# Hybrid layer: modulated projections, gated scan, latent attention, gated feed-forward

A Trainium2 kernel in Tile, and a series of changes to it. Each change is traced through the code, then its result is given.

The kernel normalises and modulates 1280 tokens. It projects them through hi and lo float32r halves on TensorE, runs a gated scan branch and an eight-head attention branch, and ends with an output projection and a gated feed-forward block. Working tiles rotate through tags: `L` with 30 slots, `W` with 5 and `R` with 12 in SBUF, and per-phase PSUM pools such as `ps3` with four `"s"` slots. The attention loop stands inside `tc.manual_schedule()` and runs `NT + 7` trips. Trip `i` issues the scores of tile `i`, the rest of the exponentials of tile `i - 1`, the transposes of tile `i - 2` and half the value products of the tile pair that holds tile `i - 4`, while `prep_steps` readies the next head. Tile's tracked reads and writes place the semaphores, and a slot passes on when its tile's last accessor is done.

## The inputs

The reference program's inputs, by name, type and shape:

~~~text
x: float32 [1, 1024, 1024]
c: float32 [1, 1024]
ctx: float32 [1, 256, 1024]
c_ctx: float32 [1024]
w_mod: float32 [1, 1024, 6144]
b_mod: float32 [1, 6144]
g_pre_mix: float32 [1, 1024]
g_post_mix: float32 [1, 1024]
g_pre_ffn: float32 [1, 1024]
g_post_ffn: float32 [1, 1024]
w_in: float32 [1, 1024, 1440]
lru_conv_w: float32 [1, 4, 512]
lru_conv_b: float32 [1, 512]
lru_w_a: float32 [1, 2, 8, 64, 64]
lru_b_a: float32 [1, 2, 512]
lru_w_x: float32 [1, 2, 8, 64, 64]
lru_b_x: float32 [1, 2, 512]
lru_lambda: float32 [1, 2, 512]
mla_g_q: float32 [1, 256]
mla_w_uq: float32 [1, 256, 768]
mla_g_kv: float32 [1, 128]
mla_w_ukv: float32 [1, 128, 1024]
w_out: float32 [1, 1024, 1024]
ffn_w_up: float32 [1, 1024, 5632]
ffn_conv_w: float32 [1, 3, 5632]
ffn_conv_b: float32 [1, 5632]
ffn_w_down: float32 [1, 2816, 1024]
~~~

## The kernel

This version passes the check below. Parts that the changes do not touch are left out, as marked.

~~~python
from contextlib import ExitStack
import concourse.bass as bass
import concourse.tile as tile
from concourse import mybir
from concourse._compat import with_exitstack
F32 = mybir.dt.float32
F32R = mybir.dt.float32r
AF = mybir.ActivationFunctionType
ALU = mybir.AluOpType
AX = mybir.AxisListType
PSUM = bass.MemoryType.PSUM
D = 1024
SEQ = 1024
CTX = 256
NTOK = SEQ + CTX
KC = 8
HEADS = 8
FF = 2816
EPS = 1e-6
TOKW = 416
_OFF = {}
_n = 0
# ... lines 23 to 26 left out
NPK = _n
@with_exitstack
def hybrid_layer_kernel(ctx: ExitStack, tc: tile.TileContext, A, out, dump=None):
    nc = tc.nc
    V, S, G, T = nc.vector, nc.scalar, nc.gpsimd, nc.tensor
    cst = ctx.enter_context(tc.tile_pool(name="cst", bufs=1))
    sp_ = ctx.enter_context(tc.tile_pool(name="sp", bufs=4))
    lp = ctx.enter_context(tc.tile_pool(name="lp", bufs=30))
    wp = ctx.enter_context(tc.tile_pool(name="wp", bufs=5))
    rp_ctx = ExitStack()
    rp = rp_ctx.enter_context(tc.tile_pool(name="rp", bufs=12, reuse_waits="tile"))
    cnt = [0]
    def L(dt=F32, shape=(128, 1024)):
        cnt[0] += 1
        return lp.tile(list(shape), dt, tag="L", name=f"l{cnt[0]}")
    def W(dt=F32, shape=(128, 1024)):
        cnt[0] += 1
        return wp.tile(list(shape), dt, tag="W", name=f"w{cnt[0]}")
    def R(dt=F32, shape=(128, 1280)):
        cnt[0] += 1
        return rp.tile(list(shape), dt, tag="R", name=f"r{cnt[0]}")
    def C(shape, dt=F32):
        cnt[0] += 1
        return cst.tile(list(shape), dt, name=f"c{cnt[0]}")
    def f(ap):
        return ap.bitcast(F32)
# ... lines 53 to 59 left out
    def lo(e, o, src, hi):
        (V if e == "v" else G).tensor_tensor(o, src, f(hi), ALU.subtract)
# ... lines 62 to 75 left out
    def rstd_of(dst, ss, n, inv):
        cnt[0] += 1
        vt = sp_.tile([128, 2, 10], F32, tag="rs", name=f"rs{cnt[0]}")
# ... lines 79 to 98 left out
    def load_x(i):
        t = xt[i] = W()
        src = A["ctx"][i * 128:(i + 1) * 128, :] if i < 2 else A["x"][(i - 2) * 128:(i - 1) * 128, :]
        return nc.sync.dma_start(out=t, in_=src)
    pe_ctx = ExitStack()
    ps0 = pe_ctx.enter_context(tc.tile_pool(name="ps0", bufs=1, space=PSUM, reuse_waits="tile"))
# ... lines 105 to 115 left out
    def h_squares(g):
        for i in (2 * g, 2 * g + 1):
            S.activation(L(), xt[i], AF.Square, accum_out=ss[:, i:i + 1])
    def h_norm(g):
        sl = slice(2 * g, 2 * g + 2)
        rstd_of(rs[:, sl], ss[:, sl], 2, 1.0 / D)
        for i in (2 * g, 2 * g + 1):
            V.tensor_scalar(out=xt[i], in0=xt[i], scalar1=rs[:, i:i + 1], scalar2=None, op0=ALU.mult)
    def h_tr(g):
        px = px_of[g] = ps0.tile([128, 8, 256], F32, tag="px", name=f"px{g}", bufs=1)
        for i in (2 * g, 2 * g + 1):
            for k in range(8):
                T.transpose(px[:, k, (i % 2) * 128:(i % 2) * 128 + 128], xt[i][:, k * 128:(k + 1) * 128], ident)
    def h_mod(g):
        px = px_of[g]
        s = 1 if g == 0 else 0
        tmps = {}
        for kq in range(2):
            if g == 0:
                hhi["c", kq], hlo["c", kq] = L(F32R, (128, 4, 256)), L(F32R, (128, 4, 256))
                tmp = L(F32, (128, 4, 256))
                if kq == 1:
                    h_squares(1)
                for jp in (0, 2):
                    for j in (jp, jp + 1):
                        k = kq * 4 + j
                        S.activation(hhi["c", kq][:, j, :], px[:, k, :], AF.Identity, scale=a1[:, k, s:s + 1],
                                     bias=s1[:, k, s:s + 1])
                    for j in (jp, jp + 1):
                        k = kq * 4 + j
                        V.tensor_scalar(out=tmp[:, j, :], in0=px[:, k, :], scalar1=a1[:, k, s:s + 1],
                                        scalar2=s1[:, k, s:s + 1], op0=ALU.mult, op1=ALU.add)
                    for j in (jp, jp + 1):
                        lo("v", hlo["c", kq][:, j, :], tmp[:, j, :], hhi["c", kq][:, j, :])
                continue
            else:
                half = (g - 1) // 2
                if (g - 1) % 2 == 0:
                    for kp in (2 * kq, 2 * kq + 1):
                        hhi[half, kp], hlo[half, kp] = L(F32R, (128, 2, 512)), L(F32R, (128, 2, 512))
            tmp = tmps[kq] = L(F32, (128, 4, 256))
            for j in range(4):
                k = kq * 4 + j
                if j < 2:
                    S.activation(tmp[:, j, :], px[:, k, :], AF.Identity, scale=a1[:, k, s:s + 1], bias=s1[:, k, s:s + 1])
                else:
                    V.tensor_scalar(out=tmp[:, j, :], in0=px[:, k, :], scalar1=a1[:, k, s:s + 1],
                                    scalar2=s1[:, k, s:s + 1], op0=ALU.mult, op1=ALU.add)
        o = ((g - 1) % 2) * 256
        for kp in range(4 if g else 0):
            src = tmps[kp // 2][:, 2 * (kp % 2):2 * (kp % 2) + 2, :]
            split(src, hhi[half, kp][:, :, o:o + 256], hlo[half, kp][:, :, o:o + 256], "g", "v")
# ... lines 168 to 178 left out
    def mod_rows(b):
        mrow[b] = L(F32, (128, 512))
        S.activation(mrow[b], mm[b], AF.Copy)
        mpt[b] = ps0.tile([128, 4, 128], F32, tag="po", name=f"mt{b}", bufs=2)
# ... lines 183 to 201 left out
    for n, (b, kp) in enumerate(order):
        if kp == 0:
            mm[b] = ps0.tile([128, 512], F32, tag="mm", name=f"mm{b}", bufs=2)
        raw = pend.pop((b, kp))
        hi, lw = L(F32R, (128, 2, 512)), L(F32R, (128, 2, 512))
        split(raw, hi, lw, "a", "v")
        for j in range(2):
            k = kp * 2 + j
            T.matmul(mm[b], cs[:, k, :], hi[:, j, :], start=(k == 0), stop=False)
            T.matmul(mm[b], cs[:, k, :], lw[:, j, :], start=False, stop=(k == 7))
        if kp == 1 and b:
            mod_rows(b - 1)
        if kp == 3 and b:
            mod_sum(b - 1)
        if n == 4:
            h_tr(0)
    split_tok(0)
    split_tok(1)
# ... lines 220 to 230 left out
    split_tok(3)
    h_mod(0)
    h_norm(1)
    ssq = C([128, 10])
# ... lines 235 to 240 left out
    def tok_mm(i, ks):
        t0 = SEQ + i * 128 if i < 2 else (i - 2) * 128
        if i not in po_of:
            po_of[i] = ps0.tile([128, TOKW], F32, tag="po", name=f"po{i}", bufs=2)
        po = po_of[i]
        for k in ks:
            a_hi, a_lo = h_rng(hhi, k, t0, 128), h_rng(hlo, k, t0, 128)
            b_hi, b_lo = wt_hi[k // 2][:, k % 2, :], wt_lo[k // 2][:, k % 2, :]
            T.matmul(po, a_hi, b_hi, start=(k == 0), stop=False)
            T.matmul(po, a_hi, b_lo, start=False, stop=False)
            T.matmul(po, a_lo, b_hi, start=False, stop=(k == 7))
    def tok_out(i):
        if i % 2 == 0:
            tokraw[i // 2] = L(F32, (128, 2, TOKW))
        raw = tokraw[i // 2][:, i % 2, :]
        S.activation(raw, po_of[i], AF.Copy)
        S.activation(junk[:, 0:256], raw[:, 0:256], AF.Square, accum_out=ssq[:, i:i + 1])
        S.activation(junk[:, 256:384], raw[:, 256:384], AF.Square, accum_out=ssk[:, i:i + 1])
    mod2 = C([128, 2, 8])
    rows_bc = {}
    def mod_steps(n, e, page, psum):
        col = (4, 3, 2, 5)[n]
        raws, acc = {}, {}
        def load(k):
            raws[k] = page()
            nc.sync.dma_start(out=raws[k][:, :D], in_=A["w_mod"][k * 128:(k + 1) * 128, col * 1024:(col + 1) * 1024])
        def step(k):
            for j in ((0, 1) if k == 0 else (k + 1,) if k < 7 else ()):
                load(j)
            c = sil[:, 2 * k:2 * k + 1]
            r = raws.pop(k)[:, :D]
            if k == 0:
                acc[0] = r
                (G if e == "g" else V).tensor_scalar(out=r, in0=r, scalar1=c, scalar2=1.0, op0=ALU.mult, op1=ALU.mult)
            elif e == "g":
                G.tensor_scalar(out=r, in0=r, scalar1=c, scalar2=1.0, op0=ALU.mult, op1=ALU.mult)
                G.tensor_tensor(acc[0], acc[0], r, ALU.add)
            else:
                V.scalar_tensor_tensor(out=acc[0], in0=r, scalar=c, in1=acc[0], op0=ALU.mult, op1=ALU.add)
        def end():
            if n >= 2:
                row, gr = page(), page()
                r0 = 2 * (n - 2)
                nc.sync.dma_start(out=row, in_=A["rows"][r0:r0 + 1, :].to_broadcast([128, D]))
                nc.sync.dma_start(out=gr, in_=A["rows"][r0 + 1:r0 + 2, :].to_broadcast([128, D]))
                rows_bc[n - 2] = row
            for a in range(2):
                po = psum()
                cols = slice(a * 512, (a + 1) * 512)
                T.matmul(po, ones, acc[0][:, cols], start=True, stop=True)
                if n < 2:
                    x = acc[0][:, cols].rearrange("p (k n) -> p k n", k=4)
                    V.tensor_tensor(x, po.rearrange("p (k n) -> p k n", k=4), ident[:, None, :].to_broadcast([128, 4, 128]), ALU.mult)
                    V.tensor_reduce(out=mod2[:, n, a * 4:(a + 1) * 4], in_=x, op=ALU.add, axis=AX.X)
                else:
                    V.tensor_tensor(row[:, cols], po, row[:, cols], ALU.add)
                    V.tensor_tensor(row[:, cols], row[:, cols], gr[:, cols], ALU.mult)
        return [lambda k=k: step(k) for k in range(8)] + [end]
    def h_step(g):
        if g < 4:
            h_mod(g + 1)
        if g < 3:
            h_squares(g + 2)
            h_norm(g + 2)
    m0, m1 = (mod_steps(n, "v", R, lambda: ps_small()) for n in (0, 1))
    m01 = [x for st in zip(m0, m1) for x in st]
    done = 0
    for g in range(5):
        if g < 3:
            load_x(2 * g + 4)
            last_x = load_x(2 * g + 5)
        tok_mm(2 * g, range(8))
        tok_out(2 * g)
        if g < 4:
            h_tr(g + 1)
        tok_mm(2 * g + 1, range(8))
        h_step(g)
        tok_out(2 * g + 1)
        for n in ((0,), (1,), (2,), (3,), ())[g]:
            for st in m01[2 * n:2 * n + 2]:
                st()
                done += 1
    tc_ms.close()
    pe_ctx.close()
    pe_ctx = ExitStack()
    ps1 = pe_ctx.enter_context(tc.tile_pool(name="ps1", bufs=2, space=PSUM, reuse_waits="tile"))
    CH3 = ((0, 512), (512, 512), (1024, 256))
    def load_w(src):
        t = W()
        nc.sync.dma_start(out=t, in_=src)
        return t
    def prep_w(raw, eh, el):
        hi, lw = W(F32R), W(F32R)
        split(raw, hi, lw, eh, el)
        return hi, lw
    def proj(w, chunks, name):
        hi, lw = w
        po = ps1.tile([128, 1536], F32, tag="big", name=name, bufs=2)
        for k in range(8):
            wh, wl = hi[:, k * 128:(k + 1) * 128], lw[:, k * 128:(k + 1) * 128]
            for t0, n in chunks:
                T.matmul(po[:, t0:t0 + n], wh, h_rng(hhi, k, t0, n), start=(k == 0), stop=False)
            for t0, n in chunks:
                T.matmul(po[:, t0:t0 + n], wh, h_rng(hlo, k, t0, n), start=False, stop=False)
            for t0, n in chunks:
                T.matmul(po[:, t0:t0 + n], wl, h_rng(hhi, k, t0, n), start=False, stop=(k == 7))
        return po
    nl, sp, z, z2, q = (C([128, 8]) for _ in range(5))
    V.tensor_scalar(out=nl, in0=P("lam"), scalar1=-1.0, scalar2=None, op0=ALU.mult)
    V.tensor_tensor(z, nl, P("lam"), ALU.max)
    S.activation(z, z, AF.Exp, scale=-1.0)
    V.tensor_scalar(out=sp, in0=z, scalar1=2.0, scalar2=None, op0=ALU.add)
# ... lines 353 to 372 left out
    SEG = ((0, SEQ), (SEQ, CTX))
# ... lines 374 to 387 left out
    def gate(m, d, g):
        wh, wl = wg[m][:, 0, d * 2 + g, :], wg[m][:, 1, d * 2 + g, :]
        po = ps1.tile([128, 1536], F32, tag="big", name=f"pg{m}{d}{g}", bufs=2)
# ... lines 391 to 404 left out
    def gates(m):
        return [(gate(m, d, 0), gate(m, d, 1)) for d in range(2)]
# ... lines 407 to 456 left out
        for p in range(5):
            raw = tokraw[p]
            for j in range(2):
                i = 2 * p + j
                V.tensor_scalar(out=raw[:, j, 256:384], in0=raw[:, j, 256:384], scalar1=rsk[:, i:i + 1], scalar2=None, op0=ALU.mult)
                if p:
                    V.tensor_scalar(out=raw[:, j, 0:256], in0=raw[:, j, 0:256], scalar1=rsq[:, i:i + 1], scalar2=None, op0=ALU.mult)
            if p == 0:
                V.tensor_copy(k_[:, 8:10, 64:96], raw[:, :, 384:416])
            else:
                t = 2 * (p - 1)
                rope(k_[:, t:t + 2, 64:96], raw[:, :, 384:416], ropet[:, 0, t:t + 2, :], ropet[:, 1, t:t + 2, :], kt1, kt2)
    ckl_ = []
    def ckv_t():
        hi, lw, cx = L(F32R), L(F32R), L(F32R, (128, 2, 256))
        ckl_.extend((hi, lw, cx))
        for c0, n in ((0, 4), (4, 4), (8, 2)):
            pt = ps1.tile([128, 512], F32, tag="sm", name=f"ck{c0}", bufs=2)
            for i in range(n):
                T.transpose(pt[:, i * 128:(i + 1) * 128], tok_of(c0 + i)[:, 256:384], ident)
            w = n * 128
            o = slice(c0 * 128, c0 * 128 + w)
            h_, l_ = (hi[:, o], lw[:, o]) if c0 < 8 else (cx[:, 0, :], cx[:, 1, :])
            S.activation(h_, pt[:, :w], AF.Copy, scale=P("gkv"))
            V.scalar_tensor_tensor(out=l_, in0=pt[:, :w], scalar=P("gkv"), in1=f(h_), op0=ALU.mult, op1=ALU.subtract)
    def ck(e, a, n):
        return ckl_[e][:, a:a + n] if a < SEQ else ckl_[2][:, e, a - SEQ:a - SEQ + n]
    def ps_small():
        cnt[0] += 1
        return ps1.tile([128, 512], F32, tag="sm", name=f"pm{cnt[0]}", bufs=2)
    order = [0, 1, 2, 4, 3, 5, 6, 7]
    after = {1: 0, 2: 1, 3: 2, 5: 3}
    ws = prep_w(load_w(A["w_fm"][0]), "a", "v")
    raw = load_w(A["w_fm"][1])
    for n, m in enumerate(order):
        po = proj(ws, CH3 if m < 4 else CH3[:2], f"pf{m}")
        if n == 0:
            with tc.issue_after(last_x.ins):
                for st in m01[done:]:
                    st()
        if n < 7:
            ws = prep_w(raw, "g", "v")
            if n < 6:
                raw = load_w(A["w_fm"][order[n + 2]])
        if m < 4:
            load_wg(m)
            conv(m, po)
        else:
            gated(m - 4, po)
        if m in after:
            au = coefs(after[m], gates(after[m]))
            if m == 5:
                tok_norm()
            scans(after[m], au)
        if m == 6:
            ckv_t()
            raw = load_w(A["w_ukv"])
            wkh, wkl = prep_w(raw, "g", "g")
    pe_ctx.close()
    pe_ctx = ExitStack()
    ps2 = pe_ctx.enter_context(tc.tile_pool(name="ps2", bufs=4, space=PSUM, reuse_waits="tile"))
    def PB(shape=(128, 1024)):
        cnt[0] += 1
        return ps2.tile(list(shape), F32, tag="b2", name=f"pb{cnt[0]}", bufs=4)
    wuq = []
    for k in range(2):
        raw = L(F32, (128, 768))
        nc.sync.dma_start(out=raw, in_=A["w_uq"][:, k * 768:(k + 1) * 768])
        h_, l_ = L(F32R, (128, 768)), L(F32R, (128, 768))
        split(raw, h_, l_, "g", "g")
# ... lines 527 to 538 left out
    def values(p):
        pv = PB((128, 2, 512))
        for j in range(2):
            t = (2 * p + j) * 128
            T.matmul(pv[:, j, :], ck(0, t, 128), wkh[:, 512:], start=True, stop=False)
            T.matmul(pv[:, j, :], ck(0, t, 128), wkl[:, 512:], start=False, stop=False)
            T.matmul(pv[:, j, :], ck(1, t, 128), wkh[:, 512:], start=False, stop=True)
        v = vraw[p] = L(F32, (128, 2, 512))
        copy("a" if p % 2 else "v", v, pv)
    kctx = L(F32, (128, 4, 256))
    kraw = {}
    def keys(p):
        pk_, pc = PB(), PB()
        m = slice(p * 128, (p + 1) * 128)
        for a, n in CH3:
            o = pk_[:, a:a + n] if a < SEQ else pc[:, 0:n]
            T.matmul(o, wkh[:, m], ck(0, a, n), start=True, stop=False)
            T.matmul(o, wkh[:, m], ck(1, a, n), start=False, stop=False)
            T.matmul(o, wkl[:, m], ck(0, a, n), start=False, stop=True)
        v = kraw[p] = L()
        copy("v", v, pk_)
        copy("a", kctx[:, p, :], pc[:, 0:256])
# ... lines 561 to 564 left out
    def queries(i):
        if i < 4:
            pq = PB((128, 2, 512))
            pq = [pq[:, n, :] for n in range(2)]
        else:
            pq = [ps3t.tile([128, 512], F32, tag="t", name=f"pq{i}{n}", bufs=3) for n in range(2)]
        t = slice(i * 128, (i + 1) * 128)
        for n in range(2):
            m = slice(n * 384, (n + 1) * 384)
            for k in range(2):
                T.matmul(pq[n][:, 0:384], cqh[k][:, t], wuq[k][0][:, m], start=(k == 0), stop=False)
                T.matmul(pq[n][:, 0:384], cqh[k][:, t], wuq[k][1][:, m], start=False, stop=False)
                T.matmul(pq[n][:, 0:384], cql[k][:, t], wuq[k][0][:, m], start=False, stop=(k == 1))
        q = qr[i] = R(F32, (128, 8, 96))
        for n in range(2):
            S.activation(q.rearrange("p (n h) d -> p n (h d)", n=2)[:, n], pq[n][:, 0:384], AF.Copy, scale=-(96.0 ** -0.5))
        cs_, sn_ = (ropet[:, c, i, None, :].to_broadcast([128, 8, 32]) for c in range(2))
        rope(q[:, :, 64:96], q[:, :, 64:96], cs_, sn_, q1, q2)
    def q_trans(half, h):
        if half == 0:
            qt[h] = L()
        if half:
            e = "o" if h % 2 else "t"
            pt = ps3t.tile([128, 512], F32, tag=e, name=f"qt{h}", bufs=1 if h % 2 else 3)
        else:
            pt = PB()
        for j in range(4):
            T.transpose(pt[0:96, j * 128:(j + 1) * 128], qr[4 * half + j][:, h, :], ident)
        copy("a" if h % 2 else "v", qt[h][0:96, half * 512:(half + 1) * 512], pt[0:96, 0:512])
    KT = [(R(F32R), R(F32R)) for _ in range(2)]
    def k_rope():
        for c0, n in ((0, 8), (8, 2)):
            o, w = c0 * 128, n * 128
            pt = PB()
            for i in range(n):
                T.transpose(pt[0:96, i * 128:(i + 1) * 128], kt[0][:, c0 + i, :], ident)
            for kh, kl in KT:
                S.activation(kh[64:96, o:o + w], pt[64:96, :w], AF.Copy)
                V.tensor_tensor(kl[64:96, o:o + w], pt[64:96, :w], f(kh[64:96, o:o + w]), ALU.subtract)
    QH, VS = {}, {}
    kcx = ropet[0:64, 0].rearrange("p t d -> p (t d)")
    def prep_steps(h):
        kh, kl = KT[h % 2]
        p, r = h // 2, slice(64 * (h % 2), 64 * (h % 2) + 64)
        odd = h % 2 == 1
        src = {}
        def qh(a):
            if a == 0:
                QH[h] = (W(F32R), W(F32R))
            copy("a", QH[h][0][0:96, a:a + 512], qt[h][0:96, a:a + 512])
        def ql(a):
            lo("g", QH[h][1][0:96, a:a + 512], qt[h][0:96, a:a + 512], QH[h][0][0:96, a:a + 512])
        def k_():
            if odd:
                src["k"] = W()
                copy("g", src["k"][0:64, :], kraw[p][r])
                copy("g", kcx, kctx[r, p, :])
        def k_of(a, n):
            if a < SEQ:
                return (src["k"][0:64] if odd else kraw[p][r])[:, a:a + n]
            return kcx if odd else kctx[r, p, :]
        def kh_(a, n):
            copy("a", kh[0:64, a:a + n], k_of(a, n))
        def kl_(a, n):
            lo("g", kl[0:64, a:a + n], k_of(a, n), kh[0:64, a:a + n])
        def v_(ps, e):
            if h not in VS:
                VS[h] = R(F32R, (128, 5, 2, 128))
            for i in ps:
                x = vraw[i][:, :, h * 64:(h + 1) * 64]
                hi, lw = VS[h][:, i, :, 0:64], VS[h][:, i, :, 64:128]
                if e == "a":
                    copy("a", hi, x)
                else:
                    lo("g", lw, x, hi)
        (a0, n0), (a1_, n1), (a2_, n2) = CH3
        return [(lambda: qh(0), k_),
                (lambda: qh(512), lambda: ql(0)),
                (lambda: kh_(a0, n0), lambda: ql(512)),
                (lambda: kh_(a1_, n1), lambda: kl_(a0, n0)),
                (lambda: kh_(a2_, n2), lambda: kl_(a1_, n1)),
                (lambda: v_((0, 1, 2), "a"), lambda: kl_(a2_, n2)),
                (lambda: v_((3, 4), "a"), lambda: v_((0, 1, 2), "g")),
                (lambda: None, lambda: v_((3, 4), "g"))]
    for p in range(5):
        values(p)
    keys(0)
    k_rope()
    st0 = prep_steps(0)
    for n in (2, 3, 4, 5, 6):
        st0[n][0]()
    for n in (3, 4, 5, 6, 7):
        st0[n][1]()
    for i in range(4):
        queries(i)
    for p in range(1, 4):
        keys(p)
    for h in range(8):
        q_trans(0, h)
    st0[0][0]()
    st0[1][1]()
    pe_ctx.close()
    if dump:
        dump("y", [ysum[m] for m in range(4)])
    pe_ctx = ExitStack()
    pe_r = ExitStack()
    ps3 = pe_ctx.enter_context(tc.tile_pool(name="ps3", bufs=4, space=PSUM, side="left", reuse_waits="tile"))
    ps3t = pe_r.enter_context(tc.tile_pool(name="ps3t", bufs=3, space=PSUM, side="right", reuse_waits="tile"))
    NT = 64
    sc, pt_, PH, OT, TP = {}, {}, {}, {}, {}
    ymla = {}
    CK = ((0, 512), (512, 512), (1024, 256))
    UN = ((0, 4), (4, 4), (8, 2))
    stat = C([128, 4, 8])
    def s_mm(i, c):
        h, t = divmod(i, 8)
        a, n = CK[c]
        ps = sc[i, c] = ps3.tile([128, 512], F32, tag="s", name=f"s{i}_{c}", bufs=4)
        q = slice(t * 128, (t + 1) * 128)
        (qh, ql), (kh, kl) = QH[h], KT[h % 2]
        T.matmul(ps[:, :n], qh[0:96, q], kh[0:96, a:a + n], start=True, stop=False)
        T.matmul(ps[:, :n], qh[0:96, q], kl[0:96, a:a + n], start=False, stop=False)
        T.matmul(ps[:, :n], ql[0:96, q], kh[0:96, a:a + n], start=False, stop=True)
    def s_min(i, c):
        V.tensor_reduce(out=stat[:, i % 4, c:c + 1], in_=sc[i, c][:, :CK[c][1]], op=ALU.min, axis=AX.X)
    def smax(i):
        V.tensor_reduce(out=stat[:, i % 4, 3:4], in_=stat[:, i % 4, 0:3], op=ALU.min, axis=AX.X)
    def exps(i, c):
        if c == 0:
            pt_[i] = R()
        a, n = CK[c]
        st = stat[:, i % 4, :]
        S.activation(pt_[i][:, a:a + n], sc.pop((i, c))[:, :n], AF.Exp, scale=-1.0, bias=st[:, 3:4],
                     accum_out=st[:, 4 + c:5 + c])
    def p_sum(i):
        V.tensor_reduce(out=stat[:, i % 4, 7:8], in_=stat[:, i % 4, 4:7], op=ALU.add, axis=AX.X)
    def p_rec(i):
        V.reciprocal(out=stat[:, i % 4, 7:8], in_=stat[:, i % 4, 7:8])
    def norm_p(i):
        p = pt_[i]
        for a, n in ((0, 512), (512, 768)):
            G.tensor_scalar(out=p[:, a:a + n], in0=p[:, a:a + n], scalar1=stat[:, i % 4, 7:8], scalar2=1.0,
                            op0=ALU.mult, op1=ALU.mult)
    def t_mm(i, u):
        c0, n = UN[u]
        ps = TP[i, u] = ps3t.tile([128, 4, 128], F32, tag="t", name=f"t{i}_{u}", bufs=3)
        for c in range(n):
            T.transpose(ps[:, c, :], pt_[i][:, (c0 + c) * 128:(c0 + c + 1) * 128], ident)
    def t_split(i, u):
        j, e = divmod(i, 2)
        n = UN[u][1]
        if (j, u) not in PH:
            if u < 2:
                PH[j, u] = (L(F32R, (128, 4, 256)), L(F32R, (128, 4, 256)))
            else:
                x = R(F32R, (128, 2, 2, 256))
                PH[j, u] = (x[:, 0], x[:, 1])
        hi, lw = (x[:, :, e * 128:(e + 1) * 128] for x in PH[j, u])
        ps = TP.pop((i, u))
        split(ps[:, 0:n, :], hi, lw, "a", "v")
    def pv(j, part):
        h = j // 4
        if part == 0:
            OT[j] = ps3t.tile([128, 256], F32, tag="o", name=f"o{j}", bufs=1)
        for c in range(5 * part, 5 * part + 5):
            u = min(c // 4, 2)
            hi, lw = (x[:, c - UN[u][0], :] for x in PH[j, u])
            v = VS[h][:, c // 2, c % 2, :]
            T.matmul(OT[j], v, hi, start=(c == 0), stop=False)
            T.matmul(OT[j], v, lw, start=False, stop=(c == 9))
    def y_of(j):
        h, q = j // 4, j % 4
        return ymla[h // 2][64 * (h % 2):64 * (h % 2) + 64, q * 256:(q + 1) * 256]
    def y_lo(j):
        if j % 8 == 0:
            ymla[j // 8] = L()
        S.activation(y_of(j), OT[j][64:128], AF.Copy)
    def y_hi(j):
        V.tensor_tensor(y_of(j), OT.pop(j)[0:64], y_of(j), ALU.add)
    wo = {}
    def wo_split(k, e):
        raw = W()
        nc.sync.dma_start(out=raw, in_=A["w_out"][k * 128:(k + 1) * 128, :])
        wo[k] = (L(F32R), L(F32R))
        for a in (0, 512):
            split(raw[:, a:a + 512], wo[k][0][:, a:a + 512], wo[k][1][:, a:a + 512], "a", e)
    def wo_steps():
        ks = ((0,), (), (1,), (2,), (), (3,), (4,), ())
        return [(lambda k=k: [wo_split(x, "g") for x in k], lambda: None) for k in ks]
    with tc.manual_schedule():
        steps = []
        m2 = mod_steps(2, "v", L, lambda: ps4x.tile([128, 1024], F32, tag="px", name="pm2", bufs=2)[:, 0:512])
        for i in range(NT + 7):
            if i >= 65 and len(m2) > 1:
                m2.pop(0)()
            if i < NT and i % 8 == 0:
                steps = prep_steps(i // 8 + 1) if i // 8 + 1 < HEADS else wo_steps()
            todo = [i] if 8 <= i < NT else {2: (0,), 3: (1,), 4: (2,), 5: (3, 4), 6: (5, 6), 7: (7,)}.get(i, ())
            yj = (i - 6) // 2 if i % 2 == 0 and i >= 6 else None
            if i < NT:
                for c in range(3):
                    s_mm(i, c)
            if 1 <= i <= NT:
                exps(i - 1, 1)
            if yj is not None and yj < NT // 2:
                y_lo(yj)
            if i < NT:
                s_min(i, 0)
            if yj is not None and yj < NT // 2:
                y_hi(yj)
            if 3 <= i < NT + 3:
                t_split(i - 3, 2)
            if 1 <= i <= NT:
                exps(i - 1, 2)
            if i < NT:
                s_min(i, 1)
                s_min(i, 2)
            if 1 <= i <= NT:
                p_sum(i - 1)
            if i < NT:
                smax(i)
            if 1 <= i <= NT:
                p_rec(i - 1)
                norm_p(i - 1)
            for n in todo if steps else ():
                for x in steps[n % 8]:
                    x()
            if 2 <= i < NT + 2:
                for u in range(3):
                    t_mm(i - 2, u)
                for u in range(2):
                    t_split(i - 2, u)
            if i < NT:
                exps(i, 0)
            if i < 2:
                queries(4 + 2 * i)
                queries(5 + 2 * i)
            if i == 2:
                for h in range(4):
                    q_trans(1, h)
                st0[1][0]()
                st0[2][1]()
            if i == 3:
                for h in range(4, 8):
                    q_trans(1, h)
            if 4 <= i < NT + 4:
                pv((i - 4) // 2, i % 2)
    pe_ctx.close()
    if dump:
        dump("mla", [ymla[p] for p in range(4)])
    x1_d = ctx.enter_context(tc.tile_pool(name="x1d", bufs=1, space=bass.MemoryType.DRAM)).tile([SEQ, D], F32, name="x1")
    a2 = C([128, 8])
    s2 = C([128, 8])
    V.tensor_tensor(a2, mod2[:, 0, :], P("bmod", 16, 8), ALU.add)
    V.scalar_tensor_tensor(out=a2, in0=a2, scalar=1.0, in1=P("gpf"), op0=ALU.add, op1=ALU.mult)
    V.tensor_tensor(s2, mod2[:, 1, :], P("bmod", 24, 8), ALU.add)
    pe_r.close()
    pe_ctx = ExitStack()
    pe_r = ExitStack()
    ps4 = pe_ctx.enter_context(tc.tile_pool(name="ps4", bufs=2, space=PSUM, side="left", reuse_waits="tile"))
    ps4x = pe_r.enter_context(tc.tile_pool(name="ps4x", bufs=2, space=PSUM, side="right", reuse_waits="tile"))
    ysrc = [ysum[m] for m in range(4)] + [ymla[p] for p in range(4)]
    ssy, rsy, ssx, rsx = (C([128, 8]) for _ in range(4))
    BLK = {}
    def blk_split(name, src, c, eh, el):
        if name not in BLK:
            BLK[name] = [(L(F32R, (128, 2, 512)), L(F32R, (128, 2, 512))) for _ in range(2)]
        for p in range(2):
            split(src[:, 2 * p:2 * p + 2, :], BLK[name][p][0][:, :, c], BLK[name][p][1][:, :, c], eh, el)
    xn = {}
    yhl = {}
    def y_half(hf):
        for k in range(8):
            t = yhl[k] = R(F32R, (128, 2, 512))
            split(ysrc[k][:, hf * 512:(hf + 1) * 512], t[:, 0], t[:, 1], "a", "g" if hf and k % 2 else "v")
    def out_tile(i):
        po = ps4.tile([128, 1024], F32, tag="o", name=f"po{i}", bufs=2)
        t = slice((i % 4) * 128, (i % 4) * 128 + 128)
        for k in range(8):
            yh, yl = yhl[k][:, 0, t], yhl[k][:, 1, t]
            for w, st, en in ((yh, k == 0, False), (yl, False, k == 7)):
                for n in range(2):
                    T.matmul(po[:, n * 512:(n + 1) * 512], w, wo[k][0][:, n * 512:(n + 1) * 512], start=st, stop=en)
                if st or w is yh:
                    for n in range(2):
                        T.matmul(po[:, n * 512:(n + 1) * 512], w, wo[k][1][:, n * 512:(n + 1) * 512], start=False, stop=False)
        return po
# ... lines 852 to 868 left out
    h2_d = ctx.enter_context(tc.tile_pool(name="h2d", bufs=1, space=bass.MemoryType.DRAM)).tile([512, D], F32, name="h2")
    def h2_tr(g):
        px_of2[g] = [ps4x.tile([128, 4, 256], F32, tag="px", name=f"qx{g}{q}", bufs=2) for q in range(2)]
        for i in (2 * g, 2 * g + 1):
            for k in range(8):
                T.transpose(px_of2[g][k // 4][:, k % 4, (i % 2) * 128:(i % 2) * 128 + 128], xn[i][:, k * 128:(k + 1) * 128], ident)
    def h2_rows(g, kq, page, na=2):
        tmp = page(F32, (128, 4, 256))
        for j in range(4):
            k = kq * 4 + j
            src = px_of2[g][kq][:, j, :]
            if j < na:
                S.activation(tmp[:, j, :], src, AF.Identity, scale=a2[:, k:k + 1], bias=s2[:, k:k + 1])
            else:
                V.tensor_scalar(out=tmp[:, j, :], in0=src, scalar1=a2[:, k:k + 1], scalar2=s2[:, k:k + 1],
                                op0=ALU.mult, op1=ALU.add)
        return tmp
    def h2_group(g):
        h2_tr(g)
        c = slice((g % 2) * 256, (g % 2) * 256 + 256)
        for kq in range(2):
            t = h2_rows(g, kq, R)
            nc.sync.dma_start(out=h2_d[(2 * g + kq) * 128:(2 * g + kq + 1) * 128, :].rearrange("p (k n) -> p k n", k=4), in_=t)
            blk_split("B21" if kq else "B11", t, c, "g", "v")
    y_half(0)
    for k in range(5, 8):
        wo_split(k, "g")
    for i in range(8):
        po = out_tile(i)
        if i == 0:
            for st in m2:
                st()
            gt1 = rows_bc[0]
        if i == 3:
            y_half(1)
        sq = resid(i, po)
        if i in (2, 4):
            h2_group(i // 2 - 1)
        if i == 4:
            with tc.issue_after(sq.ins):
                raw0 = load_w(A["w_up"][0]), load_w(A["w_up"][FF // 128])
    rp_ctx.close()
    NP = FF // 128
    fp = ctx.enter_context(tc.tile_pool(name="fp", bufs=15, reuse_waits="tile"))
    pe_ctx.close()
    pe_ctx = ExitStack()
    ps5 = pe_ctx.enter_context(tc.tile_pool(name="ps5", bufs=4, space=PSUM, side="left", reuse_waits="tile"))
    def Fp(dt=F32, shape=(128, 1024)):
        cnt[0] += 1
        return fp.tile(list(shape), dt, tag="F", name=f"f{cnt[0]}")
    ps5r = []
    def bank(left):
        cnt[0] += 1
        left = left or not ps5r
        return (ps5 if left else ps5r[0]).tile([128, 512], F32, tag="ul" if left else "ur", name=f"b{cnt[0]}", bufs=4)
    def load_up(j):
        return load_w(A["w_up"][j]), load_w(A["w_up"][j + NP])
    def up_steps(u, g):
        o = {}
        t = {}
        def two(a, b):
# ... lines 930 to 932 left out
        def hi_a():
            S.activation(two("A11", "A12"), u, AF.Copy)
        def lo_a():
            lo("v", t["A11", "A12"][1], u, t["A11", "A12"][0])
# ... lines 937 to 940 left out
        def lo_22():
            lo("v", t[0][:, rh], g[:, rh], t[0][:, lh])
# ... lines 943 to 947 left out
        def hi_u():
            S.activation(two("S2", "S4"), u, AF.Copy)
        def lo_u():
            lo("v", t["S2", "S4"][1], u, t["S2", "S4"][0])
        def hi_g():
            S.activation(two("S3", "S1"), g, AF.Copy)
        def lo_g():
            lo("v", t["S3", "S1"][1], g, t["S3", "S1"][0])
        return o, dict(hi_a=hi_a, lo_a=lo_a, hi_22=hi_22, lo_22=lo_22, sums=sums, hi_u=hi_u, lo_u=lo_u, hi_g=hi_g, lo_g=lo_g)
    nb = [0]
    def prod(*wb, mid=None):
        nb[0] += 1
        po = bank(nb[0] % 2)
        for w, b in wb:
            if mid and b != wb[0][1]:
                mid()
            for k in range(4):
                wh, wl = (x[:, k * 128:(k + 1) * 128] for x in w)
                bh, bl = (x[:, k % 2, :] for x in BLK[b][k // 2])
                T.matmul(po, wh, bh, start=k == 0 and b == wb[0][1], stop=False)
                T.matmul(po, wh, bl, start=False, stop=False)
                T.matmul(po, wl, bh, start=False, stop=k == 3 and b == wb[-1][1])
        return po
    act_d = ctx.enter_context(tc.tile_pool(name="actd", bufs=1, space=bass.MemoryType.DRAM)).tile([NP * 128, D], F32, name="act")
    lh, rh = slice(0, 512), slice(512, 1024)
    class Pair:
        def __init__(self, j, w=None):
            self.j, self.w, self.b = j, w, {}
# ... lines 976 to 979 left out
        def e1(self):
            self.e = Fp()
            S.activation(self.e[:, lh], self.b.pop(1), AF.Copy)
        def e2(self):
            self.u = Fp()
            V.tensor_tensor(self.u[:, lh], self.b.pop(2), self.e[:, lh], ALU.add)
        def e6(self):
            V.tensor_tensor(self.e[:, lh], self.b.pop(6), self.e[:, lh], ALU.add)
        def e7(self):
            V.tensor_tensor(self.e[:, rh], self.b.pop(7), self.e[:, lh], ALU.add)
        def e5(self):
            self.g = Fp()
            b = self.b.pop(5)
            V.tensor_tensor(self.g[:, rh], b, self.e[:, rh], ALU.add)
            V.tensor_tensor(self.e[:, lh], b, self.e[:, lh], ALU.add)
        def e4(self):
            V.tensor_tensor(self.g[:, lh], self.b.pop(4), self.e[:, rh], ALU.add)
        def e3(self):
            V.tensor_tensor(self.u[:, rh], self.b.pop(3), self.e[:, lh], ALU.add)
        def tap(self, g):
            j = self.j + g * NP
# ... lines 1001 to 1011 left out
        def silu(self):
            S.activation(self.xg, self.xg, AF.Silu)
# ... lines 1014 to 1016 left out
    def cols(g):
        return slice((g % 2) * 256, (g % 2) * 256 + 256)
# ... lines 1019 to 1036 left out
    def t3_sum(g):
        G.tensor_tensor(tm[g, 0], tm[g, 1], tm[g, 0], ALU.subtract)
    def t4_sum(g):
        G.tensor_tensor(tm[g, 2], tm[g, 3], tm[g, 2], ALU.subtract)
# ... lines 1041 to 1047 left out
    def split_dn(j, e, lo_on, page=None):
        page = page or (L if e else Fp)
        t = (wd if e else act)[j] = page(F32R), page(F32R)
        split(raw_dn.pop((j, e)), *t, "a", lo_on)
    def prep_dn(j):
        for e in range(2):
            load_dn(j, e)
            split_dn(j, e, "g" if e else "v")
    with tc.manual_schedule():
# ... lines 1057 to 1067 left out
        c11 = prod((a0["A11"], "B11"), (a0["A12"], "B21"))
        o, st = up_steps(*raw)
        p1 = Pair(1, o)
        o2, st2 = up_steps(*load_up(2))
        st["hi_a"]()
        st["hi_22"]()
        rows(2)
        st["lo_22"]()
        st["lo_a"]()
        S.activation(p0.u[:, lh], c11, AF.Copy)
        c21 = prod((a0["A21"], "B11"), (a0["A22"], "B21"), mid=lambda: h2_tr(3))
        t1_of(2)
        t3_sum(2)
        st["sums"]()
        S.activation(p0.g[:, lh], c21, AF.Copy)
        p1.p(1)
# ... lines 1084 to 1088 left out
        ps5r.append(pe_r.enter_context(tc.tile_pool(name="ps5r", bufs=4, space=PSUM, side="right", reuse_waits="tile")))
        t2_of(2)
        for n in ("hi_g", "lo_g"):
            st[n]()
        t1_of(3)
        for n in ("hi_u", "lo_u"):
            st[n]()
        t2_of(3)
        t3_sum(3)
# ... lines 1098 to 1116 left out
        for j in range(1, NP):
            if j + 1 < NP:
                if j == 1:
                    o, st = o2, {n: st2[n] for n in ("sums", "hi_u", "lo_u", "hi_g", "lo_g")}
                else:
                    o, st = up_steps(*raw)
                if j + 2 < NP:
                    raw = load_up(j + 2)
# ... lines 1125 to 1129 left out
            else:
                o, nxt = None, None
                st = dict(lo_a=lambda: (split_dn(0, 1, "v", L), load_dn(1, 0)), sums=lambda: (split_dn(0, 0, "v", L), load_dn(2, 1)),
                          hi_u=lambda: (split_dn(1, 1, "g", L), load_dn(2, 0)), hi_g=lambda: split_dn(1, 0, "v", L),
                          lo_g=lambda: split_dn(2, 1, "g", L))
            do = lambda n: st.get(n, lambda: None)()
            if j > 1:
                if j > 2:
# ... lines 1138 to 1166 left out
            if j == 1:
                st.pop("hi_u")()
                st.pop("lo_u")()
                last.silu()
            last.gate()
# ... lines 1172 to 1196 left out
    ps6 = ctx.enter_context(tc.tile_pool(name="ps6", bufs=2, space=PSUM, side="left", reuse_waits="tile"))
    ps6r = ctx.enter_context(tc.tile_pool(name="ps6r", bufs=2, space=PSUM, side="right", reuse_waits="tile"))
    def down(js, i, cut=False):
        t = slice(i * 128, (i + 1) * 128)
        for ns in ((0,), (1,)) if cut else ((0, 1),):
            nd[0] += 1
            po = (ps6, ps6r)[nd[0] % 2].tile([128, 1024], F32, tag="d" + "lr"[nd[0] % 2], name=f"d{nd[0]}", bufs=2)
            for q, j in enumerate(js):
                ah, al = act[j]
                for w, v, st, en in ((ah, 0, q == 0, False), (ah, 1, False, False), (al, 0, False, q == len(js) - 1)):
                    for n in ns:
                        T.matmul(po[:, n * 512:(n + 1) * 512], w[:, t], wd[j][v][:, n * 512:(n + 1) * 512], start=st, stop=en)
            c = slice(ns[0] * 512, ns[-1] * 512 + 512)
            if y2[i] is None:
# ... lines 1211 to 1226 left out
    GR = ((0, 1, 2), (3, 4, 5, 6), (7, 8, 9, 10), (11, 12, 13, 14), (15, 16, 17, 18), (19, 20, 21))
    m3 = mod_steps(3, "v", L, lambda: ps6.tile([128, 1024], F32, tag="dl", name="pm3", bufs=2)[:, 0:512])
    m3.reverse()
    for n, js in enumerate(GR):
# ... lines 1231 to 1233 left out
        if n:
            while m3 and len(m3) > 9 - 3 * n:
                m3.pop()()
        if n == 4:
            gt2 = rows_bc[1]
        for i in range(8):
            down(js, i, n == 5 and i == 7)
            if n == 5:
                fin(i)
# ... lines 1243 to 1248 left out
    def fm(v, n):
        return np.ascontiguousarray(v.reshape(n, 128).T)
# ... lines 1251 to 1305 left out
def kernel(**inputs):
# ... lines 1307 to 1311 left out
    aps = {k: nc.dram_tensor(f"in_{k}", v.shape, mybir.dt.from_np(v.dtype), kind="ExternalInput").ap()
           for k, v in arrays.items()}
    o = nc.dram_tensor("out_y", (SEQ, D), F32, kind="ExternalOutput").ap()
# ... lines 1315 to 1319 left out
~~~

## The check

Each version is built for the chip and then run in the instruction-level simulator with its race detector on. The run must end, and the outputs must be finite and agree with the reference within bounds. A version can fail by a data race (a PSUM bank conflict among them), a semaphore race, a deadlock, NaN or inf, wrong values, a read of memory that it has not written, or a refusal by the build. The simulator fills memory that was never written with NaN and refuses most reads of bytes that still belong to an earlier tile. Tile gives a tile its slot at its first write; tiles of one tag take their slots in the order in which the code first writes them, while other ready work may be reordered; a deadlock over slots is found when the kernel is built.

## Change 1, to the kernel above

~~~diff
--- before.py
+++ after.py
@@ -297,29 +297,25 @@
                     V.tensor_tensor(row[:, cols], row[:, cols], gr[:, cols], ALU.mult)
         return [lambda k=k: step(k) for k in range(8)] + [end]
     def h_step(g):
-        if g < 4:
-            h_mod(g + 1)
         if g < 3:
             h_squares(g + 2)
             h_norm(g + 2)
-    m0, m1 = (mod_steps(n, "v", R, lambda: ps_small()) for n in (0, 1))
-    m01 = [x for st in zip(m0, m1) for x in st]
-    done = 0
+        if g < 4:
+            h_tr(g + 1)
+            h_mod(g + 1)
     for g in range(5):
         if g < 3:
             load_x(2 * g + 4)
             last_x = load_x(2 * g + 5)
+        if g:
+            h_step(g)
         tok_mm(2 * g, range(8))
         tok_out(2 * g)
-        if g < 4:
-            h_tr(g + 1)
-        tok_mm(2 * g + 1, range(8))
-        h_step(g)
+        tok_mm(2 * g + 1, range(4))
+        if g == 0:
+            h_step(0)
+        tok_mm(2 * g + 1, range(4, 8))
         tok_out(2 * g + 1)
-        for n in ((0,), (1,), (2,), (3,), ())[g]:
-            for st in m01[2 * n:2 * n + 2]:
-                st()
-                done += 1
     tc_ms.close()
     pe_ctx.close()
     pe_ctx = ExitStack()
@@ -484,6 +480,7 @@
     def ps_small():
         cnt[0] += 1
         return ps1.tile([128, 512], F32, tag="sm", name=f"pm{cnt[0]}", bufs=2)
+    m0, m1 = (mod_steps(n, e, R, ps_small) for n, e in ((0, "v"), (1, "g")))
     order = [0, 1, 2, 4, 3, 5, 6, 7]
     after = {1: 0, 2: 1, 3: 2, 5: 3}
     ws = prep_w(load_w(A["w_fm"][0]), "a", "v")
@@ -492,8 +489,9 @@
         po = proj(ws, CH3 if m < 4 else CH3[:2], f"pf{m}")
         if n == 0:
             with tc.issue_after(last_x.ins):
-                for st in m01[done:]:
-                    st()
+                for st in zip(m0, m1):
+                    st[0]()
+                    st[1]()
         if n < 7:
             ws = prep_w(raw, "g", "v")
             if n < 6:
@@ -753,10 +751,7 @@
         return [(lambda k=k: [wo_split(x, "g") for x in k], lambda: None) for k in ks]
     with tc.manual_schedule():
         steps = []
-        m2 = mod_steps(2, "v", L, lambda: ps4x.tile([128, 1024], F32, tag="px", name="pm2", bufs=2)[:, 0:512])
         for i in range(NT + 7):
-            if i >= 65 and len(m2) > 1:
-                m2.pop(0)()
             if i < NT and i % 8 == 0:
                 steps = prep_steps(i // 8 + 1) if i // 8 + 1 < HEADS else wo_steps()
             todo = [i] if 8 <= i < NT else {2: (0,), 3: (1,), 4: (2,), 5: (3, 4), 6: (5, 6), 7: (7,)}.get(i, ())
@@ -896,7 +891,7 @@
     for i in range(8):
         po = out_tile(i)
         if i == 0:
-            for st in m2:
+            for st in mod_steps(2, "v", L, lambda: ps4x.tile([128, 1024], F32, tag="px", name="pm2", bufs=2)[:, 0:512]):
                 st()
             gt1 = rows_bc[0]
         if i == 3:
~~~

The change runs every step of the first two `mod_steps` lists after the first `proj`, `m1` on `G`, runs `m2` whole at `out_tile(0)`, and moves `h_tr` into a reordered `h_step`. Two things are to be checked: whether the `R` pages of the interleaved `m0` and `m1` get slots without waiting on later work, and whether each `tok_mm` reads `hhi` and `hlo` columns that an earlier `h_mod` wrote.

`step(0)` loads pages 0 and 1, and each `step(k)` for `k` from 1 to 6 loads page `k + 1`. Page 0 stays as `acc[0]` until `end`; every other page has its last use in its own step. A list needs at most three pages together: `acc[0]`, page `k` and page `k + 1`. `zip(m0, m1)` therefore needs six of the 12 `R` slots, and a new page waits only for work that the code issues earlier. `end` takes no page when `n < 2`. `issue_after` points back to `last_x`, traced in trip 2 of the loop above. No page waits on later work.

`tok_mm(0)` and `tok_mm(1)` start at columns 1024 and 1152, which `h_mod(0)` writes before the loop. For `g` from 1 to 4, `tok_mm(2 * g)` and `tok_mm(2 * g + 1)` read the 256 columns from `256 * (g - 1)`. `h_mod(g)` writes exactly these, through `half = (g - 1) // 2` and `o`. It is called by `h_step(g - 1)`, which runs in trip `g - 1`. Every read follows its write, and Tile tracks that dependency.

Verdict: it passes the check.

Result: the version passed the check.

## Change 2, on top of change 1

~~~diff
--- before.py
+++ after.py
@@ -646,7 +646,8 @@
                 (lambda: None, lambda: v_((3, 4), "g"))]
     for p in range(5):
         values(p)
-    keys(0)
+    for p in range(4):
+        keys(p)
     k_rope()
     st0 = prep_steps(0)
     for n in (2, 3, 4, 5, 6):
@@ -655,8 +656,6 @@
         st0[n][1]()
     for i in range(4):
         queries(i)
-    for p in range(1, 4):
-        keys(p)
     for h in range(8):
         q_trans(0, h)
     st0[0][0]()
@@ -754,11 +753,22 @@
         for i in range(NT + 7):
             if i < NT and i % 8 == 0:
                 steps = prep_steps(i // 8 + 1) if i // 8 + 1 < HEADS else wo_steps()
-            todo = [i] if 8 <= i < NT else {2: (0,), 3: (1,), 4: (2,), 5: (3, 4), 6: (5, 6), 7: (7,)}.get(i, ())
+            step = steps[i % 8] if steps and i < NT else None
             yj = (i - 6) // 2 if i % 2 == 0 and i >= 6 else None
             if i < NT:
                 for c in range(3):
                     s_mm(i, c)
+            if i < 2:
+                queries(4 + 2 * i)
+                queries(5 + 2 * i)
+            if i == 2:
+                for h in range(4):
+                    q_trans(1, h)
+                st0[1][0]()
+                st0[2][1]()
+            if i == 3:
+                for h in range(4, 8):
+                    q_trans(1, h)
             if 1 <= i <= NT:
                 exps(i - 1, 1)
             if yj is not None and yj < NT // 2:
@@ -781,9 +791,9 @@
             if 1 <= i <= NT:
                 p_rec(i - 1)
                 norm_p(i - 1)
-            for n in todo if steps else ():
-                for x in steps[n % 8]:
-                    x()
+            if step:
+                step[0]()
+                step[1]()
             if 2 <= i < NT + 2:
                 for u in range(3):
                     t_mm(i - 2, u)
~~~

The change runs all `keys` before `k_rope`, adds a copy of the late `queries`, `q_trans` and `st0` block after `s_mm` while the original stays, and runs `steps[i % 8]` at every `i` below `NT`. Two things are to be checked: whether `qt[1]` columns 512 to 1023 are written before head 1's `qh(512)` reads them, and whether `ropet` still holds the rotation table when the last `queries` reads it, given `kcx`.

Head 1's `qh(512)` is in `steps[1]`, so it now runs at `i` = 1, while `q_trans(1, 1)` writes those columns of `qt[1]` at `i` = 2. Its `k_` runs at `i` = 0 and copies keys into `kcx`, which is `ropet[0:64, 0]`, before `queries(6)` and `queries(7)` read that plane at `i` = 1. Both places are faults, but they show only in a run, and slots are settled when the kernel is built.

Tag `"s"` has four slots. Trip 0 takes three, `s1_0` takes the fourth, and `s1_1` takes the one that `exps(0, 0)` frees. `s_mm(1, 2)` needs the slot of `s0_1`, whose last reader is `exps(0, 1)`.

Under `tc.manual_schedule()` each engine keeps the code's order, and `queries(6)` now stands between these two calls. On ScalarE `exps(0, 1)` is behind the activations of `queries(6)`. They wait for its matmuls, which on TensorE are behind `s_mm(1, 2)`. That matmul waits for `exps(0, 1)`, so the circle is closed.

Verdict: it deadlocks.

Result: the version deadlocked.

~~~text
DeadlockException: Deadlock detected!
Tile s1_2_2477 (needed by I-2478, InstMatmult from kernel.py::682) is waiting for a slot of tag 's' of pool 'ps3' (bufs=4); all of that tag's slots are held by s0_1_2357, s0_2_2361, s1_0_2469, s1_1_2473.
If the tiles on a line above must be live at the same time, raise bufs= for their tag or give some of them another tag.
  line 1320, in kernel: with tile.TileContext(nc) as tc:
~~~

## Change 3, on top of change 1

This one passes the check and is taken as given; a later change starts from it.

~~~diff
--- before.py
+++ after.py
@@ -646,7 +646,8 @@
                 (lambda: None, lambda: v_((3, 4), "g"))]
     for p in range(5):
         values(p)
-    keys(0)
+    for p in range(4):
+        keys(p)
     k_rope()
     st0 = prep_steps(0)
     for n in (2, 3, 4, 5, 6):
~~~

## Change 4, on top of change 3

~~~diff
--- before.py
+++ after.py
@@ -656,8 +656,6 @@
         st0[n][1]()
     for i in range(4):
         queries(i)
-    for p in range(1, 4):
-        keys(p)
     for h in range(8):
         q_trans(0, h)
     st0[0][0]()
@@ -792,17 +790,6 @@
                     t_split(i - 2, u)
             if i < NT:
                 exps(i, 0)
-            if i < 2:
-                queries(4 + 2 * i)
-                queries(5 + 2 * i)
-            if i == 2:
-                for h in range(4):
-                    q_trans(1, h)
-                st0[1][0]()
-                st0[2][1]()
-            if i == 3:
-                for h in range(4, 8):
-                    q_trans(1, h)
             if 4 <= i < NT + 4:
                 pv((i - 4) // 2, i % 2)
     pe_ctx.close()
~~~

The change deletes the second `keys` loop and the block in the main loop that calls `queries` for tiles 4 to 7, `q_trans(1, h)`, `st0[1][0]` and `st0[2][1]`. Two things are to be checked: whether `qt[h]` columns 512 to 1023 are written before `prep_steps` reads them, and whether both `QH[0]` tiles hold columns 512 to 1023 before `s_mm(4, c)` reads them.

`q_trans(0, h)` fills `qt[h][0:96, 0:512]`, and the deleted block held the only calls with `half` equal to 1. Nothing now writes columns 512 to 1023 of any `qt[h]`. `todo` gives step 1 at `i` = 3, where head 1's `qh(512)` copies `qt[1][0:96, 512:1024]`. `lp` has 30 slots and `h_mod` alone writes 30 `L` tiles much earlier, so these bytes still belong to earlier tiles of the tag; in a slot not used before they would never have been written. The read fails there either way.

`st0[0][0]` and `st0[1][1]` fill columns 0 to 511 of the two `QH[0]` tiles; the deleted `st0[1][0]` and `st0[2][1]` were to fill the rest. `s_mm(4, c)` reads columns 512 to 639 of both, which is a second fault.

It is met later. `s4_0` is the thirteenth tile on four slots, so it waits for `exps(2, 2)` to release `s2_2`, and TensorE has `t_mm(1, u)` ahead of it too. On ScalarE `qh(512)` follows `exps(2, 2)` directly.

Verdict: it reads memory that it has not written, or goes out of bounds.

Result: the version read memory that it had not written, or went out of bounds.

~~~text
RuntimeError: Attempt to read data for sbuf tensor l326_2290 (id: 305) accessed memory that's potentially conflicting with
  - l128_642 (line 41, id: 133)
  - l145_872 (line 41, id: 150)
~~~

## Change 5, on top of change 1

~~~diff
--- before.py
+++ after.py
@@ -759,6 +759,17 @@
             if i < NT:
                 for c in range(3):
                     s_mm(i, c)
+            if i < 2:
+                queries(4 + 2 * i)
+                queries(5 + 2 * i)
+            if i == 2:
+                for h in range(4):
+                    q_trans(1, h)
+                st0[1][0]()
+                st0[2][1]()
+            if i == 3:
+                for h in range(4, 8):
+                    q_trans(1, h)
             if 1 <= i <= NT:
                 exps(i - 1, 1)
             if yj is not None and yj < NT // 2:
~~~

The change adds a copy of the `queries`, `q_trans` and `st0` block after `s_mm` and keeps the original, so that work runs twice. Two things are to be checked: whether each added `R` tile and `ps3t` tile of tag `"t"` gets a slot without waiting on later instructions such as `t_split(0, 2)`, and whether rewriting `qt` and `QH[0]` leaves right values for every reader.

A `queries` call takes two of the three `"t"` slots, and its own activations free them. In trip 3 `t0_2` is held until `t_split(0, 2)`, which leaves two slots for the added `q_trans`. Among `R` tiles, four in `KT`, `VS[0]`, `pt_[0]`, and `qr[4]` and `qr[5]` twice make ten of 12, and the added `qr[6]` and `qr[7]` fit. The second run of the block stores the same values from the same sources, since `k_` first changes `kcx` at `i` = 2. Neither place fails on its own count.

What decides is the position of the added block. Tag `"s"` has four slots: trip 0 fills three, `s1_0` the fourth, and `s1_1` the one that `exps(0, 0)` frees. `s_mm(1, 2)` must wait for `exps(0, 1)` to release `s0_1`.

Under `tc.manual_schedule()` engines keep the code's order. On ScalarE `exps(0, 1)` is now behind the activations of the added `queries(6)`. These need matmuls that TensorE holds behind `s_mm(1, 2)`. Each waits for the next, and the build finds the deadlock.

Verdict: it deadlocks.

Result: the version deadlocked.

~~~text
DeadlockException: Deadlock detected!
Tile s1_2_2471 (needed by I-2472, InstMatmult from kernel.py::683) is waiting for a slot of tag 's' of pool 'ps3' (bufs=4); all of that tag's slots are held by s0_1_2357, s0_2_2361, s1_0_2463, s1_1_2467.
If the tiles on a line above must be live at the same time, raise bufs= for their tag or give some of them another tag.
  line 1321, in kernel: with tile.TileContext(nc) as tc:
~~~

## Change 6, on top of change 1

~~~diff
--- before.py
+++ after.py
@@ -750,11 +750,14 @@
         ks = ((0,), (), (1,), (2,), (), (3,), (4,), ())
         return [(lambda k=k: [wo_split(x, "g") for x in k], lambda: None) for k in ks]
     with tc.manual_schedule():
+        for st in prep_steps(0):
+            for x in st:
+                x()
         steps = []
         for i in range(NT + 7):
             if i < NT and i % 8 == 0:
                 steps = prep_steps(i // 8 + 1) if i // 8 + 1 < HEADS else wo_steps()
-            todo = [i] if 8 <= i < NT else {2: (0,), 3: (1,), 4: (2,), 5: (3, 4), 6: (5, 6), 7: (7,)}.get(i, ())
+            step = steps[i % 8] if steps and i < NT else None
             yj = (i - 6) // 2 if i % 2 == 0 and i >= 6 else None
             if i < NT:
                 for c in range(3):
@@ -781,9 +784,9 @@
             if 1 <= i <= NT:
                 p_rec(i - 1)
                 norm_p(i - 1)
-            for n in todo if steps else ():
-                for x in steps[n % 8]:
-                    x()
+            if step:
+                step[0]()
+                step[1]()
             if 2 <= i < NT + 2:
                 for u in range(3):
                     t_mm(i - 2, u)
~~~

The change runs all of `prep_steps(0)` again before the main loop and runs `steps[i % 8]` at every `i` below `NT` instead of the `todo` schedule. Two things are to be checked: whether columns 512 to 1023 of `qt[0]` and `qt[1]` are written before `qh(512)` reads them, and whether `ropet` still holds the rotation table when `queries(4)` to `queries(7)` read it, given `kcx`.

The added loop calls head 0's `qh(512)` before trip 0, and it reads `qt[0][0:96, 512:1024]`. `q_trans(0, 0)` filled columns 0 to 511 only; `q_trans(1, 0)` fills the rest at `i` = 2. The read stands first in the code, so Tile has no earlier write to hold it behind, and the later write waits for the read instead. `lp` has 30 slots and `h_mod` alone writes 30 `L` tiles long before, so these bytes still belong to earlier tiles; in a slot not used before they would never have been written. The read fails either way. Head 1's `qh(512)` repeats the fault at `i` = 1, ahead of `q_trans(1, 1)` at `i` = 2.

Head 0's `k_` does nothing, because `odd` is false. Head 1's `k_` runs at `i` = 0 and copies keys into `kcx`, which is `ropet[0:64, 0]`. `queries(4)` stands after it in the same trip, so `queries(4)` to `queries(7)` rotate by a spoiled plane. That would show only in the compared values.

The read of `qt[0]` comes first: ScalarE is a strict FIFO, and this copy precedes every instruction of the main loop on it.

Verdict: it reads memory that it has not written, or goes out of bounds.

Result: the version read memory that it had not written, or went out of bounds.

~~~text
RuntimeError: Attempt to read data for sbuf tensor l324_2283 (id: 304) accessed memory that's potentially conflicting with
  - l124_568 (line 41, id: 129)
  - l144_815 (line 41, id: 149)
~~~
